# A change to a kernel

A Trainium2 kernel in raw Bass. Each change is traced through the code before it is run; then its result is given, and at the end why.

## The inputs

From the reference program:

~~~python
D_MODEL = 1024
BATCH = 1
SEQ = 128
DEPTH = 2
DEC_BATCH = 1
DEC_SEQ = 256
PAST_LEN = 128
GRID_W = 64
N_MIXERS = 2
N_RWKV_LAYERS = (DEPTH + 1) // 2
N_NA_LAYERS = DEPTH // 2
HEAD_DIM = 64
N_HEADS = D_MODEL // HEAD_DIM
DECAY_LORA = 64
ICLR_LORA = 64
GATE_LORA = 128
WIN_ROWS = 8
WIN_COLS = 16
N_GROUPS = 4
EXPERTS_PER_GROUP = 4
N_EXPERTS = N_GROUPS * EXPERTS_PER_GROUP
TOP_K_IN_GROUP = 2
D_EXPERT = 256
N_MOD = 6
NORM_EPS = 1e-6
GN_EPS = 64e-5
ATTN_BLOCK = 128
kernel_name = 'bidir_rwkv7_natten_hmoe_step'
~~~

The reference program's inputs, by name, type and shape:

~~~text
x_prompt: float32 [1, 128, 1024]
x_sample: float32 [1, 256, 1024]
c: float32 [1, 1024]
state_rwkv: float32 [1, 1, 2, 16, 64, 64]
cache_na_k: float32 [1, 1, 128, 16, 64]
cache_na_v: float32 [1, 1, 128, 16, 64]
c_ctx: float32 [1024]
norm_mix: float32 [2, 1024]
norm_ffn: float32 [2, 1024]
ada_w: float32 [2, 1024, 6144]
ada_b: float32 [2, 6144]
rwkv_mu: float32 [1, 6, 1024]
rwkv_w_r: float32 [1, 1024, 1024]
rwkv_w_k: float32 [1, 1024, 1024]
rwkv_w_v: float32 [1, 1024, 1024]
rwkv_w_o: float32 [1, 1024, 1024]
rwkv_w0: float32 [1, 2, 1024]
rwkv_w1: float32 [1, 2, 1024, 64]
rwkv_w2: float32 [1, 2, 64, 1024]
rwkv_a0: float32 [1, 2, 1024]
rwkv_a1: float32 [1, 2, 1024, 64]
rwkv_a2: float32 [1, 2, 64, 1024]
rwkv_g1: float32 [1, 1024, 128]
rwkv_g2: float32 [1, 128, 1024]
rwkv_k_k: float32 [1, 1024]
rwkv_k_a: float32 [1, 1024]
rwkv_r_k: float32 [1, 16, 64]
rwkv_lnx_g: float32 [1, 1024]
rwkv_lnx_b: float32 [1, 1024]
na_w_qkv: float32 [1, 1024, 3072]
na_w_o: float32 [1, 1024, 1024]
na_rpb: float32 [1, 16, 15, 31]
moe_w_grp: float32 [2, 1024, 4]
moe_b_grp: float32 [2, 4]
moe_w_exp: float32 [2, 1024, 16]
moe_b_exp: float32 [2, 16]
moe_w1: float32 [2, 16, 1024, 256]
moe_w3: float32 [2, 16, 1024, 256]
moe_w2: float32 [2, 16, 256, 1024]
final_norm: float32 [1024]
~~~

## The kernel

This version passes the check below. Parts that the changes do not touch are left out, as marked.

~~~python
from contextlib import ExitStack
import numpy as np
import concourse.bass as bass
from concourse import mybir
F32 = mybir.dt.float32
BF16 = mybir.dt.bfloat16
I32 = mybir.dt.int32
ALU = mybir.AluOpType
ACT = mybir.ActivationFunctionType
AX = mybir.AxisListType
P = 128
D = 1024
DC = D // P
CTX, LAT = 128, 256
T = CTX + LAT
NT = T // P
H, HD = 16, 64
# ... lines 18 to 25 stand in the diff
EPS, GN_EPS = 1e-6, 64e-5
GRID, ROWS = 64, LAT // 64
WIN_C = 16
BIG = 1e30
# ... lines 30 to 33 left out
S_Y, S_PF, S_PB, S_AF, S_AB, S_R, S_K, S_V, S_NKK = range(9)
NSLAB = 9
def constants():
# ... lines 37 to 52 left out
    earlier = s[:, None] < s[None, :]
# ... lines 54 to 58 left out
    for l in range(LEVELS + 1):
        m = 1 << l
        for d in range(2):
            early = [n for n in range(P) if (n // m) % 2 == d]
            for j, n in enumerate(early):
                for t in range(P):
                    level[t, d, l, j] = float(t // (2 * m) == n // (2 * m) and (t // m) % 2 != d)
    out["c_level"] = level.reshape(P, 2 * (LEVELS + 1) * HD)
    col = np.arange(GRID)
    start = np.clip(col - WIN_C // 2, 0, GRID - WIN_C)[:, None]
# ... lines 69 to 75 stand in the diff
        self.nc, self.a, self.ctx = nc, a, ctx
        self.taken = 0
        self.arrival = []
        self.used = {}
        self.overflow = [0] * OVER
        self.plan = []
        sb = self.sb
        self.slab = sb("slab", [P, NSLAB, SLAB])
        self.ring = sb("ring", [P, NS, PIECE])
        self.ws = sb("ws", [P, 9984])
        self.ident = sb("ident", [P, P])
# ... lines 87 to 94 left out
        self.epe = sb("epe", [P, 2, DC, NT])
        self.headsum = sb("headsum", [P, DC, H])
        self.causal = sb("causal", [P, 2, 2, P], BF16)
        self.level = sb("level", [P, 2, LEVELS + 1, HD], BF16)
# ... lines 99 to 105 stand in the diff
    def sb(self, name, shape, dt=F32):
        return self.ctx.enter_context(self.nc.sbuf_tensor(name, shape, dt))
    def sem(self, name):
        self.phase_sems.append(self.nc.alloc_semaphore(name=name))
# ... lines 110 to 126 left out
def add_pieces(k):
    a = k.a
    def whole(src, parts=DC):
# ... lines 130 to 142 left out
    def gate_out(slot):
        return [(k.ring[:, slot, 0:D], a["rwkv_g2"][0])]
    plan = [whole(cols(a["ada_w"][0], j)) for j in range(24)]
    plan += [lora_in, gate_in]
# ... lines 147 to 165 stand in the diff
    k.plan = plan
    raised = [0] * NS
    for n, piece in enumerate(plan):
        raised[n % NS] += 16 * len(piece(n % NS)) if piece else 0
        k.arrival.append(raised[n % NS])
def load_piece(k, eng, n, first=0):
# ... lines 172 to 178 stand in the diff
        eng.wait_ge(sem, value)
    for dst, src in k.plan[n](slot):
        eng.dma_start(dst, src).then_inc(k.ring_in[slot], 16)
def take_piece(k, eng, n):
    eng.wait_ge(k.ring_in[n % NS], k.arrival[n])
    return k.ring[:, n % NS, :]
def prefetch(k, eng, first, last):
    for n in range(first + NS, last + NS):
        load_piece(k, eng, n, first)
def piece_cols(w):
    return w.rearrange("p (c n) -> p c n", c=DC)
def load_tokens(k, eng, dst, sem):
    eng.dma_start(dst[:, 0, :], k.a["x_prompt"][0]).then_inc(sem, 16)
    eng.dma_start(dst[:, 1:NT, :], k.a["x_sample"][0].rearrange("(n p) d -> p n d", p=P)).then_inc(sem, 16)
def phase_inputs(k):
    nc, a = k.nc, k.a
    consts_in, vec_in, x_in = k.sem("consts_in"), k.sem("vec_in"), k.sem("x_in")
    vec_t, vec_ok, x_t, x_half = k.sem("vec_t"), k.sem("vec_ok"), k.sem("x_t"), k.sem("x_half")
    sig_c, masks_in = k.sem("sig_c"), k.sem("masks_in")
    rows = [k.ws[0:n, 128 * i:128 * i + 128] for i, n in enumerate((128, 48, 96))]
# ... lines 199 to 204 left out
    def _(block):
        @block.sync
        def _(sp):
            sp.dma_start(k.ident[:], a["c_ident"]).then_inc(consts_in, 16)
            rvecs = [("norm_mix", 0, 16), ("norm_ffn", 16, 16), ("final_norm", 32, 8), ("c", 40, 8), ("c_ctx", 48, 8),
                     ("rwkv_mu", 56, 48), ("rwkv_k_k", 104, 8), ("rwkv_k_a", 112, 8), ("rwkv_r_k", 120, 8)]
            for n, at, m in rvecs:
                sp.dma_start(rows[0][at:at + m, :], flat(a[n])).then_inc(vec_in, 16)
            for n, at, m in (("rwkv_w0", 0, 16), ("rwkv_a0", 16, 16), ("rwkv_lnx_g", 32, 8), ("rwkv_lnx_b", 40, 8)):
                sp.dma_start(rows[1][at:at + m, :], flat(a[n])).then_inc(vec_in, 16)
            sp.dma_start(rows[2], flat(a["ada_b"])).then_inc(vec_in, 16)
# ... lines 216 to 218 left out
        def _(act):
# ... lines 220 to 226 left out
            nc.scalar.activation(k.silu_c[:, :, 0:1], c2[:, :, 1:2], ACT.Silu).then_inc(sig_c, 1)
            nc.scalar.activation(k.silu_c[:, :, 1:2], c2[:, :, 0:1], ACT.Silu).then_inc(sig_c, 1)
            act.wait_ge(x_t, 4)
            nc.scalar.copy(x3[:, 4:8, :], k.psum[:, 4:8, 0:T]).then_inc(x_half, 1)
# ... lines 231 to 266 left out
def phase_ada(k, layer):
    nc = k.nc
    first = k.taken
    k.taken += 24
    multiplied, copied, turned, added = (k.sem(f"ada{layer}_{n}") for n in ("multiplied", "copied", "turned", "added"))
    rows = k.ws[0:2, 0:48 * P]
    acc = k.psum[:, NS, 0:96]
    @k.block()
    def _(block):
# ... lines 276 to 293 left out
        def _(sp):
            with sp.Fori(0, 3) as i:
                for u in range(NS):
                    sp.wait_ge(multiplied, NS * i + u + 1)
                    src = k.a["ada_w"][layer][:, bass.ds(256 * NS * i + 256 * (NS + u), 256)]
# ... lines 299 to 373 left out
    first = k.taken
# ... lines 375 to 466 left out
def phase_rwkv_rates(k):
    nc = k.nc
    first = k.taken
# ... lines 470 to 486 left out
    def _(block):
        @block.tensor
        def _(pe):
            w = take_piece(k, pe, first)
            def outer(i, src):
                for d in range(2):
                    rows = slice(HD * d, HD * d + HD)
                    for c in range(DC):
                        o = 16 * i + 8 * d + c
                        if c >= 3:
                            pe.wait_ge(z_read, o - 2)
                        elif i:
                            pe.wait_ge(z_read, 8 * (2 * i + d - 1))
                        nc.tensor.matmul(z_bank(d, c), w[rows, D * i + c * P:D * i + c * P + P], src[rows, :],
                                         start=True, stop=True).then_inc(z_done, 1)
# ... lines 502 to 587 left out
def phase_scan(k):
# ... lines 589 to 596 left out
    x_init, r_done, r_ok, u_done, u_ok, y_done, y_ok = (
        pair(n) for n in ("x_init", "r_done", "r_ok", "u_done", "u_ok", "y_done", "y_ok"))
# ... lines 599 to 605 left out
        n, after = TILE[step][d], TILE[min(step + 1, 2)][d]
# ... lines 607 to 642 left out
    def _(block):
        @block.tensor
        def _(pe):
# ... lines 646 to 653 left out
            for step in range(3):
                with pe.Fori(0, 2) as half:
                    for odd in range(2):
# ... lines 657 to 736 left out
                        for d, b in enumerate(D2):
                            if step < 2:
                                pe.wait_ge((s_copied, s_step)[step][d], (step + 1) * q + (step + 1))
                            for u in range(4):
                                e, c = u // 2, u % 2
                                rows = slice(64 * e, 64 * e + 64)
# ... lines 743 to 749 left out
        def _(act):
            def exps(d, q, n, odd):
# ... lines 752 to 754 left out
                ins = (exc, inc, inc) if d == 0 else (inc, exc, exc)
# ... lines 756 to 789 left out
        def _(dve):
# ... lines 791 to 812 left out
            def masked(step, q, d, i):
                b = D2[d]
                dve.wait_ge(a_done[d], at(step, q, 2, i + 1))
                src = k.psum[:, b.bank + 2 * i:b.bank + 2 * i + 2, :].rearrange("p e (c g t) -> p (e c) g t", c=2, g=2)
                dst = (b.ab, b.ak)[i].rearrange("p e c g t -> p (e c) g t")
# ... lines 818 to 826 left out
            for step in range(3):
                with dve.Fori(0, 2) as half:
                    for odd in range(2):
# ... lines 830 to 832 left out
                        for l in range(NL):
                            for d, b in enumerate(D2):
                                dve.wait_ge(t_done[d], at(step, q, NL, l + 1))
                                if l < 2:
                                    src = b.halves(k.psum[:, b.bank, :].rearrange("p (u t) -> p u t", u=4), l)[:, :, :, d, :]
                                else:
                                    src = k.psum[:, b.bank, 0:256].rearrange("p (u b m) -> p u b m", u=4, m=1 << l)
# ... lines 840 to 842 left out
                            for d, b in enumerate(D2):
                                early = b.halves(b.x, l)[:, :, :, d, :]
                                if l == 0:
                                    dve.wait_ge(x_init[d], at(step, q, 1, 1))
                                    dve.wait_ge(t_ok[d], at(step, q, NL, 1))
                                    src = b.t1.rearrange("p u (b m) -> p u b m", m=1)
                                else:
                                    dve.wait_ge(x_done[d], at(step, q, NL - 1, l))
                                    dve.wait_ge(x_ok[d], at(step, q, NL, l))
                                    src = k.psum[:, b.bank + 1, 0:256].rearrange("p (u b m) -> p u b m", u=4, m=1 << l)
# ... lines 853 to 871 left out
                        for d, b in enumerate(D2):
# ... lines 873 to 876 left out
                            for e in range(2):
                                rows = slice(64 * e, 64 * e + 64)
                                y = k.act3(S_Y)[rows, bass.ds(2 * q, 2), P * n:P * n + P]
                                src = k.psum[rows, b.bank + 3 * e, 0:256].rearrange("p (c t) -> p c t", c=2)
# ... lines 881 to 919 left out
        def _(sp):
            new = k.a["new_state"][0, 0]
            with sp.Fori(0, 4) as q:
                for d, b in enumerate(D2):
                    sp.wait_ge(s_copied[d], q + 1)
                    dst = new[d][bass.ds(4 * q, 4)]
# ... lines 926 to 934 left out
def phase_rwkv_out(k):
    nc = k.nc
    first = k.taken
# ... lines 938 to 951 left out
    def _(block):
# ... lines 953 to 1017 left out
        def _(pool):
            for g in range(4):
                nc.gpsimd.tensor_tensor(tb[:, 2 * g:2 * g + 2, :], af[:, 2 * g:2 * g + 2, :], ab[:, 2 * g:2 * g + 2, :], ALU.add).then_inc(rates_sum, 1)
        @block.scalar
        def _(act):
            for c in range(DC):
# ... lines 1024 to 1027 left out
                nc.scalar.copy(af[:, c, :], k.psum[:, 3 + c % 2, 0:T]).then_inc(bonus_read, 1)
            act.wait_ge(var_eps, 1)
            nc.scalar.activation(root, var, ACT.Sqrt).then_inc(var_root, 1)
            for c in range(DC):
                act.wait_ge(x_turned, c + 1)
                nc.scalar.copy(x[:, c, :], k.psum[:, 3 + c % 2, 0:T]).then_inc(x_read, 1)
# ... lines 1034 to 1038 left out
        def _(dve):
            nc.vector.tensor_scalar(omka2, k.omka[:], 2.0, None, ALU.mult).then_inc(omka2_ok, 1)
            dve.wait_ge(omka2_ok, 1)
            for c in range(DC):
                dve.wait_ge(mean_done, c + 1)
                nc.vector.scalar_tensor_tensor(y[:, c, :], k.psum[:, c % 2, 0:T], -1.0 / HD, y[:, c, :], ALU.mult, ALU.add).then_inc(less_mean, 1)
                dve.wait_ge(rates_sum, c // 2 + 1)
                nc.vector.tensor_scalar(tb[:, c, :], tb[:, c, :], k.vec[:, V_KA + c:V_KA + c + 1], omka2[:, c:c + 1],
                                        ALU.mult, ALU.add).then_inc(bonus_a, 1)
# ... lines 1048 to 1057 left out
            nc.vector.tensor_scalar(var, k.psum[0:H, 2, 0:T], 1.0 / HD, GN_EPS, ALU.mult, ALU.add).then_inc(var_eps, 1)
            dve.wait_ge(var_root, 1)
            nc.vector.reciprocal(rstd, root).then_inc(rstd_ok, 1)
            for c in range(DC + 1):
# ... lines 1062 to 1064 left out
                if c:
                    b = c - 1
                    dve.wait_ge(y_affine, b + 1)
                    nc.vector.tensor_tensor(y[:, b, :], y[:, b, :], af[:, b, :], ALU.add).then_inc(y_bonus, 1)
# ... lines 1069 to 1075 left out
def load_router(k, layer, eng, sem):
    a = k.a
    w, bias = k.ws[:, 0:DC * 20].rearrange("p (c n) -> p c n", c=DC), k.ws[:, 160:180]
    for n, lo, hi in (("grp", 0, 4), ("exp", 4, 20)):
# ... lines 1080 to 1086 stand in the diff
             "placed", "listed")
    logit_done, step, exps, rows_turned, rows_read, rows_out, chosen, ranked, placed, listed = (
        k.sem(f"router{layer}_{n}") for n in names)
    h, rows = k.act3(h_slab), k.tok3(S_R)
    w = k.ws[:, 0:DC * 20].rearrange("p (c n) -> p c n", c=DC)
# ... lines 1092 to 1097 stand in the diff
        v = k.ws[:, at[0]:at[0] + n]
        at[0] += n
        names = "abc"[:len(shape)]
        return v if len(shape) == 1 else v.rearrange(f"p ({' '.join(names)}) -> p {' '.join(names)}",
                                                     **dict(zip(names, shape)))
    lg, gmax, rel, gexp, gsum, one_g, top = buf(NT, 20), buf(NT), buf(NT, 4), buf(NT, 4), buf(NT), buf(NT, 4), buf(NT)
    sel, le, m1, d1, one1, d2, m2, one2, e2 = (buf(NT, 4, 4), buf(NT, 4), buf(NT), buf(NT, 4), buf(NT, 4), buf(NT, 4),
                                               buf(NT), buf(NT, 4), buf(NT))
    den, t4 = buf(NT), buf(NT, 4)
    at[0] = 1200
    pick = buf(2, NT, NE)
# ... lines 1109 to 1115 stand in the diff
        return v.unsqueeze(2).to_broadcast([P, NT, n])
    @k.block()
    def _(block):
        @block.sync
        def _(sp):
            for n in range(NT):
                sp.wait_ge(rows_read, 2 * n + 2)
                sp.dma_start(a["h_rows"][P * n:P * n + P, :], rows[:, n, :]).then_inc(rows_out, 16)
            sp.wait_ge(rows_out, 16 * NT)
        @block.tensor
        def _(pe):
# ... lines 1127 to 1130 left out
            for n in range(NT):
                for g in range(2):
                    i = 2 * n + g
                    if i >= 4:
                        pe.wait_ge(rows_read, i - 3)
# ... lines 1136 to 1139 left out
            for n in range(NT):
                for m in range(n + 1):
                    nc.tensor.matmul(k.psum[:, 7, NE * n:NE * n + NE], k.causal[:, 0, 0, :] if m == n else ones,
                                     both[:, NE * m:NE * m + NE], start=m == 0, stop=m == n)
            for m in range(NT):
                last = nc.tensor.matmul(k.psum[:, 7, 3 * NE:4 * NE], ones, both[:, NE * m:NE * m + NE], start=m == 0, stop=m == NT - 1)
# ... lines 1146 to 1158 stand in the diff
            nc.scalar.activation(e2, m2, ACT.Exp).then_inc(exps, 1)
        @block.gpsimd
        def _(pool):
            nc.gpsimd.memset(ones, 1.0).then_inc(chosen, 1)
        @block.vector
        def _(dve):
            n = [0]
            def then(ins):
                n[0] += 1
                ins.then_inc(step, 1)
                dve.wait_ge(step, n[0])
# ... lines 1170 to 1191 left out
            for i, one in enumerate((one1, one2)):
                then(nc.vector.tensor_tensor(pick[:, i].rearrange("p n (g j) -> p n g j", g=NG),
                                             one_g.unsqueeze(3).to_broadcast([P, NT, 4, 4]),
                                             one.unsqueeze(2).to_broadcast([P, NT, 4, 4]), ALU.mult))
# ... lines 1196 to 1204 stand in the diff
                                         over_at.unsqueeze(1).to_broadcast([P, OVER, NE]), ALU.is_ge))
# ... lines 1206 to 1215 stand in the diff
            then(nc.vector.tensor_tensor(blk, blk, part, ALU.mult))
            then(nc.vector.tensor_tensor(blk, blk, count[:, 0:NE].unsqueeze(1).to_broadcast([P, NT, NE]), ALU.add))
            for src, dst in ((pos, pos_f), (blk, blk_f)):
                for i in range(2):
# ... lines 1220 to 1237 stand in the diff
            then(nc.vector.scalar_tensor_tensor(den, e2, 1.0, gsum, ALU.add, ALU.mult))
# ... lines 1239 to 1434 stand in the diff
    weighed, summed, y_turned, x_added = (k.sem(f"moe{layer}_{n}") for n in ("weighed", "summed", "y_turned", "x_added"))
    got = [k.tok3(S_R), k.tok3(S_PF)]
    x = k.act3(x_slab)
    weight = k.ws[:, WEIGHT_AT:WEIGHT_AT + 2 * NT].rearrange("p (k n) -> p k n", k=2)
    @k.block()
    def _(block):
        @block.gpsimd
        def _(pool):
            for n in range(NT):
                for i in range(2):
                    nc.gpsimd.indirect_dma_start(got[i][:, n, :], None, a["y_rows"],
                                                 bass.IndirectOffsetOnAxis(ap=k.slots[:, NT * i + n:NT * i + n + 1], axis=0)).then_inc(fetched[n], 16)
# ... lines 1447 to 1455 left out
        def _(dve):
            for n in range(NT):
# ... lines 1458 to 1460 left out
                nc.vector.scalar_tensor_tensor(got[1][:, n, :], got[1][:, n, :], weight[:, 1, n:n + 1], got[0][:, n, :],
                                               ALU.mult, ALU.add).then_inc(summed, 1)
# ... lines 1463 to 1465 left out
def phase_qkv(k):
    nc, a = k.nc, k.a
    first = k.taken
    k.taken += 12
    proj, read_out, kt_done, kt_ok, stored = (k.sem("qkv_" + n) for n in ("done", "read", "kt_done", "kt_ok", "stored"))
    padded, rpb_in, pad_out, cap_in, bias_in, capped = (
        k.sem("bias_" + n) for n in ("padded", "rpb_in", "pad_out", "cap_in", "in", "capped"))
    q_lat = k.sem("q_lat_ok")
    ctx_in, kc_done, kc_ok = (k.sem("ctx_" + n) for n in ("in", "kc_done", "kc_ok"))
# ... lines 1475 to 1486 left out
    def _(block):
# ... lines 1488 to 1524 left out
        def _(act):
# ... lines 1526 to 1531 left out
            for half in range(2):
                for e in range(6):
                    row = e + 5 - half
                    src = bass.AP(tensor=a["scratch"].tensor, offset=row * P, ap=[[1, GRID], [15 * P, H], [1, GRID]])
# ... lines 1536 to 1548 left out
        def _(dve):
# ... lines 1550 to 1554 left out
            for g in range(4):
                part = bias[:, 4 * g:4 * g + 4].rearrange("p h e n -> p (h e) n")
# ... lines 1557 to 1559 left out
def phase_attention(k):
# ... lines 1561 to 1568 left out
    LK = LAT + CTX
    UNITS = [(0, 1), (1, 1), (0, 0), (0, 2), (1, 2), (1, 0)]
# ... lines 1571 to 1573 left out
    turned = [k.ws[:, 4096 + LK * i:4096 + LK * i + (LK if n else CTX)] for i, (e, n) in enumerate(UNITS)]
    neg_max, total, inverse = (k.ws[:, 8000 + 8 * i:8006 + 8 * i] for i in range(3))
    def passes(eng, one):
        one(0, 0, first=True)
# ... lines 1578 to 1584 left out
    def _(block):
        @block.tensor
        def _(pe):
            def scores(c, odd, i):
                e, n = UNITS[i]
                qs, ks, kcs = sets[odd]
                rows = slice(64 * e, 64 * e + 64)
# ... lines 1592 to 1608 left out
            def one(c, odd, first=False, last=False):
                for i, (e, n) in enumerate(UNITS):
# ... lines 1611 to 1613 left out
                    for j in range(3 if n else 1):
                        ins = nc.tensor.matmul(k.psum[:, 6 + i % 2, P * j:P * j + P], probs[i][:, P * j:P * j + P], k.ident[:],
# ... lines 1616 to 1642 left out
        def _(act):
            def exponents(c, i):
                act.wait_ge(m_ok, 6 * c + (i + 1))
                src = probs[i] if UNITS[i][1] else k.psum[:, i, 0:CTX]
# ... lines 1647 to 1657 left out
        def _(dve):
            def maxima(c, i):
                e, n = UNITS[i]
                src = k.psum[:, i, :]
# ... lines 1662 to 1692 left out
    first = k.taken
# ... lines 1694 to 1732 left out
def phase_store(k, y_slab, out_slab):
    nc = k.nc
    turned, read_out, stored = (k.sem("store_" + n) for n in ("turned", "read", "stored"))
    y, out = k.act3(y_slab), k.tok3(out_slab)
    @k.block()
    def _(block):
# ... lines 1739 to 1746 left out
        def _(dve):
            for n in range(NT):
                for g in range(2):
                    dve.wait_ge(turned, 2 * n + g + 1)
                    nc.vector.tensor_copy(out[:, n, 512 * g:512 * g + 512], k.psum[:, 2 * n + g, :]).then_inc(read_out, 1)
        @block.sync
        def _(sp):
            for n in range(NT):
                sp.wait_ge(read_out, 2 * n + 2)
                dst = k.a["y_prompt"][0] if n == 0 else k.a["y_sample"][0, P * (n - 1):P * n, :]
                sp.dma_start(dst, out[:, n, :]).then_inc(stored, 16)
# ... lines 1758 to 1795 left out
def kernel(**inputs):
# ... lines 1797 to 1800 left out
    given = {n: np.ascontiguousarray(inputs[n]) for n in INPUTS}
    for n, x in {**given, **constants()}.items():
        arrays[n] = x
        a[n] = nc.dram_tensor(n, x.shape, F32, kind="ExternalInput").ap()
# ... lines 1805 to 1811 stand in the diff
    got = run_bass_kernel_spmd(nc, [arrays], core_ids=[0]).results[0]
    return tuple(got[n] for n, _ in OUTPUTS)
~~~

## The check

Each version is built for the chip and then run in the instruction-level simulator with its race detector on. The run must end, and the outputs must be finite and agree with the reference within bounds. A version can fail by a data race, a semaphore race, a deadlock, NaN or inf, wrong values, a read of memory that it has not written, or a refusal by the build. The simulator fills memory that was never written with NaN and refuses most reads of bytes that still belong to an earlier tile.

## Change 1, to the kernel above

~~~diff
--- before.py
+++ after.py
@@ -18,8 +18,11 @@
 NS = 6
 PIECE = 2048
 NE, DE = 16, 256
-OVER = 2 * T // (P + 1)
+BT = 64
+OVER = 2 * T // (BT + 1)
 BLOCKS = NE + OVER
+PAIRS = (BLOCKS + 1) // 2
+THRESHOLDS = T // BT - 1
 NG, EPG = 4, 4
 LEVELS = 6
 DECAY = float(np.exp(-0.5))
@@ -69,7 +72,8 @@
     cap = np.where((col[None] >= start) & (col[None] < start + WIN_C), 3e38, -BIG)
     out["c_cap"] = np.concatenate([cap[::-1], cap[::-1]])
     out["c_order"] = np.tile(np.arange(EPG, 0, -1.0), (P, NT)).reshape(P, NT * EPG)
-    out["c_count"] = np.concatenate([np.tile(s, (P, 1)), s[:, None] + P * np.arange(NT)], 1)
+    out["c_count"] = np.concatenate([np.tile(s, (P, 1)), s[:, None] + P * np.arange(NT),
+                                     np.tile(BT * np.arange(1.0, THRESHOLDS + 1), (P, 1))], 1)
     return {k: np.ascontiguousarray(v, dtype=np.float32) for k, v in out.items()}
 class Kernel:
     def __init__(self, nc, a, ctx):
@@ -99,7 +103,7 @@
         self.ones16 = sb("ones16", [P, P + NT * NE], BF16)
         self.slots = self.slab[:, S_K, DC * T:DC * T + 2 * NT].bitcast(I32)
         self.overflow_expert = self.slab[:, S_K, DC * T + 8:DC * T + 8 + OVER].bitcast(I32)
-        self.block_tokens = self.slab[:, S_V, DC * T:DC * T + BLOCKS].bitcast(I32)
+        self.block_tokens = self.slab[:, S_V, DC * T:DC * T + PAIRS].bitcast(I32)
         self.psum = ctx.enter_context(nc.psum_tensor("psum", [P, 8, 512], F32))
         self.ring_in = [nc.alloc_semaphore(name=f"ring_in{i}") for i in range(NS)]
         self.phase_sems = []
@@ -147,19 +151,18 @@
     for n in ("rwkv_w_r", "rwkv_w_k", "rwkv_w_v"):
         plan += [whole(cols(a[n][0], j)) for j in range(4)]
     plan += [lora_out] + [None] * NS + [gate_out] + [whole(cols(a["rwkv_w_o"][0], j)) for j in range(4)] + [None] * 4
-    def block_piece(name, layer, b, parts):
+    def block_piece(name, layer, b):
         def piece(slot):
             e = b if b < NE else bass.ds(k.overflow[b - NE], 1)
             src = a[name][layer][e] if b < NE else a[name][layer][e].rearrange("e r n -> (e r) n")
-            return [(k.ring[:, slot, :].rearrange("p (c n) -> p c n", c=parts), src.rearrange("(c p) n -> p c n", p=P))]
+            return [(k.ring[:, slot, :], src.rearrange("(p c) n -> p (c n)", p=P))]
         return piece
     def experts(layer):
-        w1, w3, w2 = ([block_piece(n, layer, b, parts) for b in range(BLOCKS)]
-                      for n, parts in (("moe_w1", DC), ("moe_w3", DC), ("moe_w2", 2)))
-        out = [w1[0], w3[0]]
-        for b in range(BLOCKS):
-            out += ([w1[b + 1], w3[b + 1]] if b + 1 < BLOCKS else []) + [w2[b]]
-        return out + [None] * 3
+        out = []
+        for p in range(PAIRS):
+            blocks = range(2 * p, min(2 * p + 2, BLOCKS))
+            out += [block_piece(n, layer, b) for n in ("moe_w1", "moe_w3", "moe_w2") for b in blocks]
+        return out + [None] * (NS * PAIRS - len(out))
     plan += experts(0) + [whole(cols(a["ada_w"][1], j)) for j in range(24)]
     plan += [whole(cols(a["na_w_qkv"][0], j)) for j in range(12)]
     plan += [whole(cols(a["na_w_o"][0], j)) for j in range(4)] + [None] * 2 + experts(1)
@@ -172,7 +175,7 @@
     if n >= len(k.plan) or k.plan[n] is None:
         return
     slot, before = n % NS, n - NS
-    if before >= first and k.plan[before] is None:
+    while before >= first and k.plan[before] is None:
         before -= NS
     if before >= first and before in k.used:
         sem, value = k.used[before]
@@ -1080,7 +1083,7 @@
         eng.dma_start(w[:, :, lo:hi], a["moe_w_" + n][layer].rearrange("(c p) n -> p c n", p=P)).then_inc(sem, 16)
         eng.dma_start(bias[:, lo:hi], a["moe_b_" + n][layer].partition_broadcast(P)).then_inc(sem, 16)
     eng.dma_start(k.ws[:, 180:192], a["c_order"]).then_inc(sem, 16)
-    eng.dma_start(k.ws[:, 1024:1024 + P + NT], a["c_count"]).then_inc(sem, 16)
+    eng.dma_start(k.ws[:, 1024:1024 + P + NT + THRESHOLDS], a["c_count"]).then_inc(sem, 16)
 def phase_router(k, layer, h_slab):
     nc, a = k.nc, k.a
     names = ("logit_done", "step", "exps", "rows_turned", "rows_read", "rows_out", "chosen", "ranked",
@@ -1092,6 +1095,7 @@
     bias, order = k.ws[:, 160:180], k.ws[:, 180:192].rearrange("p (n j) -> p n j", n=NT)
     count = k.ws[:, 1024:1024 + P]
     token = k.ws[:, 1024 + P:1024 + P + NT]
+    bound = k.ws[:, 1024 + P + NT:1024 + P + NT + THRESHOLDS]
     at = [192]
     def buf(*shape):
         n = int(np.prod(shape))
@@ -1109,7 +1113,8 @@
     rank, high, blk, pos, part = (buf(NT, NE) for _ in range(5))
     over, over_sum, over_at, flags = buf(NE), buf(NE), buf(NE), buf(OVER, NE)
     found, slot_f, blk_f, pos_f = buf(OVER), buf(2, NT), buf(2, NT), buf(2, NT)
-    in_pos, in_blk = buf(2 * NT, P), buf(2 * NT, BLOCKS)
+    in_pos, in_blk = buf(2 * NT, BT), buf(2 * NT, 2 * PAIRS)
+    beyond, passed = buf(NE, THRESHOLDS), buf(NT * NE, THRESHOLDS)
     both, ones = k.ones16[:, P:P + NT * NE], k.ones16[:, 0:P]
     weight = k.ws[:, WEIGHT_AT:WEIGHT_AT + 2 * NT].rearrange("p (k n) -> p k n", k=2)
     def wide(v, n=4):
@@ -1146,13 +1151,16 @@
             last.then_inc(ranked, 1)
             pe.wait_ge(placed, 2)
             for i in range(2 * NT):
-                last = nc.tensor.matmul(k.psum[:, 0, 0:BLOCKS], in_pos[:, i, :], in_blk[:, i, :], start=i == 0, stop=i == 2 * NT - 1)
+                for g in range(2):
+                    last = nc.tensor.matmul(k.psum[BT * g:BT * g + BT, 0, 0:PAIRS], in_pos[:, i, :], in_blk[:, i, g::2],
+                                            start=i == 0, stop=i == 2 * NT - 1)
             last.then_inc(listed, 1)
         @block.scalar
         def _(act):
             for i in range(2 * NT):
                 act.wait_ge(rows_turned, i + 1)
-                nc.scalar.copy(rows[:, i // 2, 512 * (i % 2):512 * (i % 2) + 512], k.psum[:, 3 + i % 4, :]).then_inc(rows_read, 1)
+                nc.scalar.copy(rows[:, i // 2, :].rearrange("t (c p) -> t p c", c=DC)[:, 64 * (i % 2):64 * (i % 2) + 64, :],
+                               k.psum[:, 3 + i % 4, :].rearrange("t (p c) -> t p c", c=DC)).then_inc(rows_read, 1)
             act.wait_ge(step, 3)
             nc.scalar.activation(gexp, rel, ACT.Exp).then_inc(exps, 1)
             act.wait_ge(step, SECOND)
@@ -1196,9 +1204,9 @@
             nc.vector.tensor_tensor(both.rearrange("p (n e) -> p n e", n=NT), pick[:, 0], pick[:, 1], ALU.add).then_inc(chosen, 1)
             dve.wait_ge(ranked, 1)
             total = k.psum[:, 7, 3 * NE:4 * NE]
-            then(nc.vector.tensor_scalar(over, total, float(P) + 0.5, None, ALU.is_ge))
-            then(nc.vector.tensor_scalar(over_at, total, 2.0 * P + 0.5, None, ALU.is_ge))
-            then(nc.vector.tensor_tensor(over, over, over_at, ALU.add))
+            then(nc.vector.tensor_tensor(beyond, total.unsqueeze(2).to_broadcast([P, NE, THRESHOLDS]),
+                                         bound.unsqueeze(1).to_broadcast([P, NE, THRESHOLDS]), ALU.is_gt))
+            then(nc.vector.tensor_reduce(over, beyond, AX.X, ALU.add))
             then(nc.vector.tensor_tensor_scan(over_sum, over, over, 0.0, ALU.add, ALU.max))
             then(nc.vector.tensor_tensor(over_at, over_sum, over, ALU.subtract))
             then(nc.vector.tensor_tensor(flags, count[:, 0:OVER].unsqueeze(2).to_broadcast([P, OVER, NE]),
@@ -1206,10 +1214,12 @@
             then(nc.vector.tensor_reduce(found, flags, AX.X, ALU.add))
             then(nc.vector.tensor_scalar(k.overflow_expert[:], found, -1.0, None, ALU.add))
             then(nc.vector.tensor_copy(rank, k.psum[:, 7, 0:NT * NE].rearrange("p (n e) -> p n e", n=NT)))
-            then(nc.vector.tensor_scalar(part, rank, float(P), None, ALU.is_ge))
-            then(nc.vector.tensor_scalar(high, rank, 2.0 * P, None, ALU.is_ge))
-            then(nc.vector.tensor_tensor(high, high, part, ALU.add))
-            then(nc.vector.scalar_tensor_tensor(pos, high, -float(P), rank, ALU.mult, ALU.add))
+            flat_rank, flat_high = (v.rearrange("p n e -> p (n e)") for v in (rank, high))
+            then(nc.vector.tensor_tensor(passed, flat_rank.unsqueeze(2).to_broadcast([P, NT * NE, THRESHOLDS]),
+                                         bound.unsqueeze(1).to_broadcast([P, NT * NE, THRESHOLDS]), ALU.is_ge))
+            then(nc.vector.tensor_reduce(flat_high, passed, AX.X, ALU.add))
+            then(nc.vector.tensor_scalar(part, rank, float(BT), None, ALU.is_ge))
+            then(nc.vector.scalar_tensor_tensor(pos, high, -float(BT), rank, ALU.mult, ALU.add))
             then(nc.vector.tensor_scalar(over_sum, over_at, NE - 1.0, None, ALU.add))
             then(nc.vector.tensor_tensor(over_sum, over_sum, count[:, 0:NE], ALU.subtract))
             then(nc.vector.tensor_tensor(blk, high, over_sum.unsqueeze(1).to_broadcast([P, NT, NE]), ALU.add))
@@ -1220,18 +1230,18 @@
                     then(nc.vector.tensor_tensor(part, pick[:, i], src, ALU.mult))
                     then(nc.vector.tensor_reduce(dst[:, i], part, AX.X, ALU.add))
             pf, bf = pos_f.rearrange("p k n -> p (k n)"), blk_f.rearrange("p k n -> p (k n)")
-            then(nc.vector.tensor_tensor(in_blk, count[:, 0:BLOCKS].unsqueeze(1).to_broadcast([P, 2 * NT, BLOCKS]),
-                                         bf.unsqueeze(2).to_broadcast([P, 2 * NT, BLOCKS]), ALU.is_equal))
+            then(nc.vector.tensor_tensor(in_blk, count[:, 0:2 * PAIRS].unsqueeze(1).to_broadcast([P, 2 * NT, 2 * PAIRS]),
+                                         bf.unsqueeze(2).to_broadcast([P, 2 * NT, 2 * PAIRS]), ALU.is_equal))
             for i in range(2):
                 both_n = in_blk[:, NT * i:NT * i + NT, :]
-                ins = nc.vector.tensor_tensor(both_n, both_n, token.unsqueeze(2).to_broadcast([P, NT, BLOCKS]), ALU.mult)
+                ins = nc.vector.tensor_tensor(both_n, both_n, token.unsqueeze(2).to_broadcast([P, NT, 2 * PAIRS]), ALU.mult)
                 if i:
                     ins.then_inc(placed, 1)
                 else:
                     then(ins)
-            nc.vector.tensor_tensor(in_pos, count.unsqueeze(1).to_broadcast([P, 2 * NT, P]),
-                                    pf.unsqueeze(2).to_broadcast([P, 2 * NT, P]), ALU.is_equal).then_inc(placed, 1)
-            then(nc.vector.scalar_tensor_tensor(slot_f.rearrange("p k n -> p (k n)"), bf, float(P), pf, ALU.mult, ALU.add))
+            nc.vector.tensor_tensor(in_pos, count[:, 0:BT].unsqueeze(1).to_broadcast([P, 2 * NT, BT]),
+                                    pf.unsqueeze(2).to_broadcast([P, 2 * NT, BT]), ALU.is_equal).then_inc(placed, 1)
+            then(nc.vector.scalar_tensor_tensor(slot_f.rearrange("p k n -> p (k n)"), bf, float(BT), pf, ALU.mult, ALU.add))
             then(nc.vector.tensor_copy(k.slots[:], slot_f.rearrange("p k n -> p (k n)")))
             dve.wait_ge(exps, 2)
             then(nc.vector.tensor_reduce(gsum, gexp, AX.X, ALU.add))
@@ -1239,196 +1249,151 @@
             then(nc.vector.reciprocal(weight[:, 0], den))
             then(nc.vector.tensor_tensor(weight[:, 1], weight[:, 0], e2, ALU.mult))
             dve.wait_ge(listed, 1)
-            then(nc.vector.tensor_copy(k.block_tokens[:], k.psum[:, 0, 0:BLOCKS]))
+            then(nc.vector.tensor_copy(k.block_tokens[:], k.psum[:, 0, 0:PAIRS]))
 SECOND = 17
 WEIGHT_AT = 1184
 def phase_moe(k, layer):
     nc, a = k.nc, k.a
     first = k.taken
-    k.taken += 66
-    names = ("gathered0", "gathered1", "y_out0", "y_out1", "turned", "turn_read", "h_done", "silu_ok", "hid_ok", "y_done", "y_half0", "y_half1")
-    gathered0, gathered1, y_out0, y_out1, turned, turn_read, h_done, silu_ok, hid_ok, y_done, y_half0, y_half1 = (
+    k.taken += NS * PAIRS
+    names = ("gathered0", "gathered1", "y_out0", "y_out1", "turned", "turn_read", "h_done", "silu_ok", "hid_ok", "flipped", "flip_ok",
+             "y_done", "y_half0", "y_half1")
+    gathered0, gathered1, y_out0, y_out1, turned, turn_read, h_done, silu_ok, hid_ok, flipped, flip_ok, y_done, y_half0, y_half1 = (
         k.sem(f"moe{layer}_{n}") for n in names)
     gathered, y_out = (gathered0, gathered1), (y_out0, y_out1)
     rows = [k.slab[:, S_R, D * i:D * i + D] for i in range(2)]
     cols_ = [k.slab[:, S_PF, D * i:D * i + D].rearrange("p (c s) -> p c s", c=DC) for i in range(2)]
     ys = [k.slab[:, S_PB, D * i:D * i + D] for i in range(2)]
-    silu = [k.ws[:, 2048 + 256 * i:2304 + 256 * i].rearrange("p (f s) -> p f s", f=2) for i in range(2)]
-    hid = [k.ws[:, 3072 + 256 * i:3328 + 256 * i].rearrange("p (f s) -> p f s", f=2) for i in range(2)]
-    def w1_at(b):
-        return 3 * b - 1 if b else 0
-    def w3_at(b):
-        return 3 * b if b else 1
-    def w2_at(b):
-        return 3 * b + 4 if b < BLOCKS - 1 else 3 * BLOCKS - 1
-    LOOPS = (BLOCKS - 5) // 2
+    silu, hid, turned_hid = ([k.ws[:, at + 256 * i:at + 256 * i + 256] for i in range(2)] for at in (2048, 3072, 4096))
+    def groups(p):
+        return range(min(2, BLOCKS - 2 * p))
+    def parts(p):
+        return BT * len(groups(p))
+    def piece_at(p, kind, g):
+        return first + NS * p + kind * len(groups(p)) + g
     @k.block()
     def _(block):
         @block.tensor
         def _(pe):
-            def arrived(i, place):
-                pe.wait_ge(k.ring_in[place % NS], i * 16 + k.arrival[first + place])
-                return k.ring[:, place % NS, :]
-            def turn(i, b):
-                pe.wait_ge(gathered[b % 2], 16 * i + 16 * (b // 2 + 1))
-                if b:
-                    pe.wait_ge(turn_read, 4 * i + 2 * b)
+            def turn(p):
+                n = parts(p)
+                pe.wait_ge(gathered[p % 2], 16 * (p // 2 + 1))
+                if p:
+                    pe.wait_ge(turn_read, 2 * p)
                 for c in range(DC):
-                    last = nc.tensor.transpose(k.psum[:, c // 4, P * (c % 4):P * (c % 4) + P],
-                                               rows[b % 2][:, P * c:P * c + P], k.ident[:])
+                    last = nc.tensor.transpose(k.psum[:, c // 4, P * (c % 4):P * (c % 4) + n],
+                                               rows[p % 2][0:n, P * c:P * c + P], k.ident[0:n, 0:n])
                 last.then_inc(turned, 1)
-            def inner(i, b):
-                w1, w3 = piece_cols(arrived(i, w1_at(b))), piece_cols(arrived(i, w3_at(b)))
-                pe.wait_ge(turn_read, 4 * i + (2 * b + 2))
-                if b >= 2:
-                    pe.wait_ge(hid_ok, 2 * i + (b - 1))
-                for j, w in enumerate((w1, w3)):
-                    for f in range(2):
-                        for c in range(DC):
-                            last = nc.tensor.matmul(k.psum[:, 2 + b % 2, P * (2 * j + f):P * (2 * j + f) + P],
-                                                    w[:, c, P * f:P * f + P], cols_[b % 2][:, c, :], start=c == 0, stop=c == DC - 1)
-                last.then_inc(h_done, 1)
-            def outer(i, b):
-                w2 = arrived(i, w2_at(b)).rearrange("p (f n) -> p f n", f=2)
-                pe.wait_ge(hid_ok, 2 * i + (b + 1))
-                if b >= 2:
-                    pe.wait_ge(y_half0, 2 * i + (b - 1))
-                    pe.wait_ge(y_half1, 2 * i + (b - 1))
+            def inner(p):
+                pe.wait_ge(turn_read, 2 * p + 2)
+                if p >= 2:
+                    pe.wait_ge(hid_ok, p - 1)
+                for kind in range(2):
+                    w = [piece_cols(take_piece(k, pe, piece_at(p, kind, g))) for g in groups(p)]
+                    for c in range(DC):
+                        for g in groups(p):
+                            last = nc.tensor.matmul(k.psum[BT * g:BT * g + BT, 2 + p % 2, DE * kind:DE * kind + DE],
+                                                    cols_[p % 2][:, c, BT * g:BT * g + BT], w[g][:, c, :],
+                                                    start=c == 0, stop=c == DC - 1)
+                    last.then_inc(h_done, 1)
+                    for g in groups(p):
+                        k.used[piece_at(p, kind, g)] = (h_done, 2 * p + kind + 1)
+            def flip(p):
+                n = parts(p)
+                pe.wait_ge(hid_ok, p + 1)
+                if p >= 2:
+                    pe.wait_ge(flip_ok, p - 1)
+                for f in range(2):
+                    at = 256 * (p % 2) + P * f
+                    last = nc.tensor.transpose(k.psum[:, 4, at:at + n], hid[p % 2][0:n, P * f:P * f + P], k.ident[0:n, 0:n])
+                last.then_inc(flipped, 1)
+            def outer(p):
+                w = [take_piece(k, pe, piece_at(p, 2, g)).rearrange("p (f n) -> p f n", f=2) for g in groups(p)]
+                pe.wait_ge(flip_ok, p + 1)
+                if p:
+                    pe.wait_ge(y_half0, p)
+                    pe.wait_ge(y_half1, p)
                 for half in range(2):
                     for f in range(2):
-                        last = nc.tensor.matmul(k.psum[:, 4 + 2 * (b % 2) + half, :], hid[b % 2][:, f, :],
-                                                w2[:, f, 512 * half:512 * half + 512], start=f == 0, stop=f == 1)
-                last.then_inc(y_done, 1)
-            turn(0, 0)
-            inner(0, 0)
-            turn(0, 1)
-            inner(0, 1)
-            turn(0, 2)
-            outer(0, 0)
-            inner(0, 2)
-            turn(0, 3)
-            outer(0, 1)
-            with pe.Fori(0, LOOPS) as i:
-                inner(i, 3)
-                turn(i, 4)
-                outer(i, 2)
-                inner(i, 4)
-                turn(i, 5)
-                outer(i, 3)
-            inner(0, BLOCKS - 2)
-            turn(0, BLOCKS - 1)
-            outer(0, BLOCKS - 3)
-            inner(0, BLOCKS - 1)
-            outer(0, BLOCKS - 2)
-            outer(0, BLOCKS - 1)
-            for b in range(BLOCKS):
-                k.used[first + w1_at(b)] = k.used[first + w3_at(b)] = (h_done, b + 1)
-                k.used[first + w2_at(b)] = (y_done, b + 1)
+                        for g in groups(p):
+                            last = nc.tensor.matmul(k.psum[BT * g:BT * g + BT, 5 + half, :],
+                                                    turned_hid[p % 2][:, P * f + BT * g:P * f + BT * g + BT],
+                                                    w[g][:, f, 512 * half:512 * half + 512], start=f == 0, stop=f == 1)
+                    last.then_inc(y_done, 1)
+                for g in groups(p):
+                    k.used[piece_at(p, 2, g)] = (y_done, 2 * p + 2)
+            turn(0)
+            for p in range(PAIRS):
+                inner(p)
+                if p + 1 < PAIRS:
+                    turn(p + 1)
+                flip(p)
+                outer(p)
         @block.sync
         def _(sp):
             k.overflow = [sp.value_load(k.overflow_expert[0:1, j:j + 1], min_val=0, max_val=NE - 1) for j in range(OVER)]
-            body = [(6, "moe_w3", 2, [(h_done, 1)]), (7, "moe_w2", 1, [(h_done, 1), (y_done, 0)]),
-                    (8, "moe_w1", 3, [(h_done, 2)]), (9, "moe_w3", 3, [(h_done, 2)]),
-                    (10, "moe_w2", 2, [(y_done, 1)]), (11, "moe_w1", 4, [(h_done, 3)])]
-            def load(i, waits, place, name, e):
-                for sem, value in waits:
-                    sp.wait_ge(sem, i * 2 + value)
-                src = a[name][layer][bass.ds(2 * i + e, 1)].rearrange("e r n -> (e r) n").rearrange("(c p) n -> p c n", p=P)
-                dst = k.ring[:, place % NS, :].rearrange("p (c n) -> p c n", c=2 if name == "moe_w2" else DC)
-                sp.dma_start(dst, src).then_inc(k.ring_in[place % NS], 16)
-            for place, name, e, waits in body:
-                load(0, waits[:1], place, name, e)
-            with sp.Fori(0, 5) as i:
-                for place, name, e, waits in body:
-                    sp.wait_ge(h_done, 1)
-                    load(i, [(sem, value + 2) for sem, value in waits], place, name, e + 2)
-            prefetch(k, sp, first + 36, first + 66)
+            prefetch(k, sp, first, first + NS * PAIRS)
         @block.gpsimd
         def _(pool):
-            def put(b):
-                pool.wait_ge(y_half0, b + 1)
-                pool.wait_ge(y_half1, b + 1)
-                pool.dma_start(a["y_rows"][P * b:P * b + P, :], ys[b % 2]).then_inc(y_out[b % 2], 16)
-            for b in range(BLOCKS):
-                if b >= 2:
-                    pool.wait_ge(turned, b - 1)
-                nc.gpsimd.indirect_dma_start(rows[b % 2], None, a["h_rows"],
-                                             bass.IndirectOffsetOnAxis(ap=k.block_tokens[:, b:b + 1], axis=0)).then_inc(gathered[b % 2], 16)
-                if b >= 4:
-                    put(b - 4)
-            for b in range(BLOCKS - 4, BLOCKS):
-                put(b)
-            pool.wait_ge(y_out0, 16 * ((BLOCKS + 1) // 2))
-            pool.wait_ge(y_out1, 16 * (BLOCKS // 2))
+            def put(p):
+                n = parts(p)
+                pool.wait_ge(y_half0, p + 1)
+                pool.wait_ge(y_half1, p + 1)
+                pool.dma_start(a["y_rows"][P * p:P * p + n, :], ys[p % 2][0:n, :]).then_inc(y_out[p % 2], 16)
+            for p in range(PAIRS):
+                n = parts(p)
+                if p >= 2:
+                    pool.wait_ge(turned, p - 1)
+                nc.gpsimd.indirect_dma_start(rows[p % 2][0:n, :], None, a["h_rows"],
+                                             bass.IndirectOffsetOnAxis(ap=k.block_tokens[0:n, p:p + 1], axis=0)).then_inc(gathered[p % 2], 16)
+                if p >= 3:
+                    put(p - 3)
+            for p in range(PAIRS - 3, PAIRS):
+                put(p)
+            pool.wait_ge(y_out0, 16 * ((PAIRS + 1) // 2))
+            pool.wait_ge(y_out1, 16 * (PAIRS // 2))
         @block.scalar
         def _(act):
-            def turn_out(i, b):
-                act.wait_ge(turned, 2 * i + (b + 1))
-                if b >= 2:
-                    act.wait_ge(h_done, 2 * i + (b - 1))
+            def turn_out(p):
+                n = parts(p)
+                act.wait_ge(turned, p + 1)
+                if p >= 2:
+                    act.wait_ge(h_done, 2 * p - 2)
                 for g in range(2):
-                    nc.scalar.copy(cols_[b % 2][:, 4 * g:4 * g + 4, :], k.psum[:, g, :].rearrange("p (c s) -> p c s", c=4)).then_inc(turn_read, 1)
-            def gate(i, b):
-                act.wait_ge(h_done, 2 * i + (b + 1))
-                if b >= 2:
-                    act.wait_ge(hid_ok, 2 * i + (b - 1))
-                nc.scalar.activation(silu[b % 2], k.psum[:, 2 + b % 2, 0:2 * P].rearrange("p (f s) -> p f s", f=2),
-                                     ACT.Silu).then_inc(silu_ok, 1)
-            def store(i, b):
-                act.wait_ge(y_done, 2 * i + (b + 1))
-                if b >= 2:
-                    act.wait_ge(y_out[b % 2], 16 * i + 16 * (b // 2))
-                nc.scalar.copy(ys[b % 2][:, 0:512], k.psum[:, 4 + 2 * (b % 2), :]).then_inc(y_half0, 1)
-            turn_out(0, 0)
-            gate(0, 0)
-            turn_out(0, 1)
-            gate(0, 1)
-            turn_out(0, 2)
-            store(0, 0)
-            gate(0, 2)
-            turn_out(0, 3)
-            store(0, 1)
-            with act.Fori(0, LOOPS) as i:
-                gate(i, 3)
-                turn_out(i, 4)
-                store(i, 2)
-                gate(i, 4)
-                turn_out(i, 5)
-                store(i, 3)
-            gate(0, BLOCKS - 2)
-            turn_out(0, BLOCKS - 1)
-            store(0, BLOCKS - 3)
-            gate(0, BLOCKS - 1)
-            store(0, BLOCKS - 2)
-            store(0, BLOCKS - 1)
+                    nc.scalar.copy(cols_[p % 2][:, 4 * g:4 * g + 4, 0:n],
+                                   k.psum[:, g, :].rearrange("p (c s) -> p c s", c=4)[:, :, 0:n]).then_inc(turn_read, 1)
+            turn_out(0)
+            for p in range(PAIRS):
+                n = parts(p)
+                act.wait_ge(h_done, 2 * p + 1)
+                if p >= 2:
+                    act.wait_ge(hid_ok, p - 1)
+                nc.scalar.activation(silu[p % 2][0:n], k.psum[0:n, 2 + p % 2, 0:DE], ACT.Silu).then_inc(silu_ok, 1)
+                if p + 1 < PAIRS:
+                    turn_out(p + 1)
+                act.wait_ge(y_done, 2 * p + 1)
+                if p >= 2:
+                    act.wait_ge(y_out[p % 2], 16 * (p // 2))
+                nc.scalar.copy(ys[p % 2][0:n, 0:512], k.psum[0:n, 5, :]).then_inc(y_half0, 1)
         @block.vector
         def _(dve):
-            def hidden(i, b):
-                dve.wait_ge(silu_ok, 2 * i + (b + 1))
-                if b >= 2:
-                    dve.wait_ge(y_done, 2 * i + (b - 1))
-                nc.vector.tensor_tensor(hid[b % 2], silu[b % 2], k.psum[:, 2 + b % 2, 2 * P:4 * P].rearrange("p (f s) -> p f s", f=2),
-                                        ALU.mult).then_inc(hid_ok, 1)
-            def store(i, b):
-                dve.wait_ge(y_done, 2 * i + (b + 1))
-                if b >= 2:
-                    dve.wait_ge(y_out[b % 2], 16 * i + 16 * (b // 2))
-                nc.vector.tensor_copy(ys[b % 2][:, 512:D], k.psum[:, 5 + 2 * (b % 2), :]).then_inc(y_half1, 1)
-            hidden(0, 0)
-            hidden(0, 1)
-            store(0, 0)
-            hidden(0, 2)
-            store(0, 1)
-            with dve.Fori(0, LOOPS) as i:
-                hidden(i, 3)
-                store(i, 2)
-                hidden(i, 4)
-                store(i, 3)
-            hidden(0, BLOCKS - 2)
-            store(0, BLOCKS - 3)
-            hidden(0, BLOCKS - 1)
-            store(0, BLOCKS - 2)
-            store(0, BLOCKS - 1)
+            for p in range(PAIRS):
+                n = parts(p)
+                dve.wait_ge(silu_ok, p + 1)
+                dve.wait_ge(h_done, 2 * p + 2)
+                if p >= 2:
+                    dve.wait_ge(flipped, p - 1)
+                nc.vector.tensor_tensor(hid[p % 2][0:n].rearrange("s (f q) -> s q f", f=2), silu[p % 2][0:n].rearrange("s (q f) -> s q f", f=2),
+                                        k.psum[0:n, 2 + p % 2, DE:2 * DE].rearrange("s (q f) -> s q f", f=2), ALU.mult).then_inc(hid_ok, 1)
+                dve.wait_ge(flipped, p + 1)
+                if p >= 2:
+                    dve.wait_ge(y_done, 2 * p - 2)
+                nc.vector.tensor_copy(turned_hid[p % 2].rearrange("q (f s) -> q f s", f=2)[:, :, 0:n],
+                                      k.psum[:, 4, 256 * (p % 2):256 * (p % 2) + 256].rearrange("q (f s) -> q f s", f=2)[:, :, 0:n]).then_inc(flip_ok, 1)
+                dve.wait_ge(y_done, 2 * p + 2)
+                if p >= 2:
+                    dve.wait_ge(y_out[p % 2], 16 * (p // 2))
+                nc.vector.tensor_copy(ys[p % 2][0:n, 512:D], k.psum[0:n, 6, :]).then_inc(y_half1, 1)
 def phase_moe_out(k, layer, x_slab):
     nc, a = k.nc, k.a
     fetched = [k.sem(f"moe{layer}_fetched{n}") for n in range(NT)]
@@ -1805,7 +1770,7 @@
     for n, shape in OUTPUTS:
         a[n] = nc.dram_tensor(n, shape, F32, kind="ExternalOutput").ap()
     a["h_rows"] = nc.dram_tensor("h_rows", (T, D), F32, kind="Internal").ap()
-    a["y_rows"] = nc.dram_tensor("y_rows", (BLOCKS * P, D), F32, kind="Internal").ap()
+    a["y_rows"] = nc.dram_tensor("y_rows", (PAIRS * P, D), F32, kind="Internal").ap()
     a["scratch"] = nc.dram_tensor("scratch", (H, 15, P), F32, kind="Internal").ap()
     with ExitStack() as ctx:
         program(nc, a, ctx)
~~~

### Trace

1. Hunks in order.
- Constants: `BT=64`, `OVER=768//65=11`, `BLOCKS=27`, `PAIRS=14`, `THRESHOLDS=5`.
- `c_count` gains 5 columns (64 to 320).
- `block_tokens` becomes 14 columns.
- `experts` gives 6 pieces per pair, with "(p c)" row order.
- `load_piece` changes `if` to `while`.
- `load_router` writes ws 1024:1160.
- Router buffers: `bound`, `in_pos` (6x64), `in_blk` (6x28), `beyond`, `passed`.
- PE lists tokens in PSUM bank 0, by 64-partition halves; ScalarE writes `rows` permuted.
- VectorE: `over`, `high`, `pos`, slots by `BT`.
- `phase_moe` is rewritten: banks 0-1 turn, 2-3 inner, 4 flip, 5-6 outer; semaphores `h_done`, `y_done` count two per pair, `flipped` and `flip_ok` are new.
- `y_rows` has 14*128 rows.

2. Router space. `count` to `bound` ends at 1160 and `weight` sits at 1184:1190. From 1200: 96 + 240 + (48+176) + (11+18) + 384 + 168 + 80 + 240 = 1461, so the end is 2661, inside ws (9984). `overflow_expert` ends at DC*T+19; the old `block_tokens` reached DC*T+21 in an equally long slab. Closed.

3. Can 11 overflow blocks fall short? An expert with n assignments needs floor((n-1)/64) extra blocks, so 12 extra blocks would take more than 12*64 = 768 assignments; 768//65 = 11. `beyond` counts total > 64k for k=1..5, enough for n up to 384. `total` is the only PSUM input, `bound` is in SBUF, so the operands are legal. For rank >= 64, `blk` = high + over_at + 15 - e + e, which is 16 + over_at at high=1. `found - 1` stays within 0..15. The slot is 64*blk + pos, and pair row 128p + 64g + pos is the same number. Closed.

4. Who writes `high`? `flat_high` is a view of `high`, written by the reduce inside `then`, before `pos` and `blk` read it. `SECOND = 17` refers to work before `pick`, and no `then` was added there. Closed.

5. Token list. `k.psum[BT * g:BT * g + BT, 0, 0:PAIRS]` interleaves two accumulation groups in bank 0. g=0 covers quadrants 0-1 and g=1 quadrants 2-3. The Trainium skill's PSUM page scopes a start's clearing to the bank times the written quadrants, so neither group clears the other. `in_blk[:, i, g::2]` has 14 columns for each g. Block 27 matches nothing, giving zeros; the last gather takes only 64 rows. Closed.

6. Row order. Source j = 8p+c of half h is feature 512h+8p+c; it lands at column c*128 + 64h + p. Chunk c, partition p' thus holds feature 8p'+c. The weight view "(p c) n" puts row 8p+c at partition p, chunk c. For w2, `hid` holds at f*128+q the hidden unit 2q+f, and w2's row 2p+f is at partition p, part f. Both products match.

7. Piece ring. 84 entries per layer: `k.taken += NS * PAIRS` is 6*14. Pair 0 is places 0..5 and pair 13 is 78, 79, 80 then three None. `piece_at(13, kind, 0)` gives 78+kind. For n=first+87, before is 81 (None), and the `while` steps to 75, w1's or w3's place of pair 12, whose `k.used` was set in the tensor function above the sync one. The first MoE place is 54, then ada 138, qkv 162, w_o 174, experts 180, all multiples of 6. Slots stay aligned for the `Fori` in ada. Closed.

8. Gather and turn. Gather p waits `turned >= p-1`, covering turn(p-2), the last reader of `rows[p%2]`. p=2 needs 1. turn(p) waits `turn_read >= 2p`: both halves of pair p-1 are copied out of banks 0-1. `cols_[p%2]` is rewritten after `h_done >= 2p-2`, the end of inner(p-2). At p=13 that is 24. Closed.

9. Inner against ScalarE. For p=0 the PE runs kind 0: 16 matmuls into bank 2, columns 0:256, both partition halves, then `last.then_inc(h_done, 1)` makes 1. Without any wait on ScalarE it goes on to kind 1: matmuls into `k.psum[BT * g:BT * g + BT, 2 + p % 2, DE * kind:DE * kind + DE]`, still bank 2, columns 256:512. ScalarE does `act.wait_ge(h_done, 2 * p + 1)`, i.e. 1, then reads `k.psum[0:n, 2 + p % 2, 0:DE]`: bank 2, partitions 0:128.
Is there a wait that keeps kind 1 away from this read? Between the two kinds the PE meets only `take_piece` for w3, a wait on `k.ring_in`, satisfied by a load and not by Silu. `hid_ok >= p-1` stands before kind 0 and concerns pair p-2. At p=5 bank 3 sees the same: `h_done` reaches 11, Silu reads, while 16 kind-1 matmuls write. At p=13 (n=64) the last 8 matmuls meet the read likewise. The columns are disjoint, but the PSUM page says a TensorE write and a ScalarE read of one bank and quadrant at one time collide whatever the columns. The removed code raised `h_done` only after both products, so its gate read a finished bank. This is an unordered pair.

10. Does the kind-1 start damage the kind-0 values? It clears only bits, not data, and kind 0 is complete. Values are kept; the hazard is the simultaneous access alone.

11. VectorE in the same bank: `dve.wait_ge(h_done, 2 * p + 2)` and `silu_ok >= p+1` put its read after kind 1 and after Silu. inner(p+2) waits `hid_ok >= p+1`. Closed.

12. Flip in bank 4, shared by both parities. flip(p) could meet VectorE's copy of pair p-1, but outer(p-1) on the PE already waited `flip_ok >= p`. Closed. `turned_hid[p%2]` is rewritten after `y_done >= 2p-2`, the end of outer(p-2).

13. Outer: half 0 is in bank 5, half 1 in bank 6. ScalarE reads 5 on `y_done >= 2p+1` while the PE writes 6, different banks. Next use waits `y_half0` and `y_half1 >= p`. `ys[p%2]` waits `y_out >= 16*(p//2)`; put(p-2) comes in Pool's iteration p+1, after a gather that needs only turn(p-1), so no cycle. Final waits: 7 puts each, 112 and 112. Closed.

14. Weighing. The arithmetic, layouts, ring and other handshakes hold. What stands is step 9: from the first pair on, ScalarE's Silu read and the PE's w3 matmuls touch the same PSUM bank and quadrants, and the w3 load wait is the only thing between them. Eleven `value_load`s on the sync engine are a lesser doubt, for which the Trainium skill states no limit. The forecast is a PSUM bank conflict in banks 2 and 3, with some chance that the detector compares only bytes.

Verdict before the run: it fails with a data race (chance of passing: 27 in 100).

### Result

The version failed with a data race.

~~~text
PsumBankConflict: PSUM bank conflict (core 0): Activation READ(psum) and the earlier PE WRITE(psum) both use PSUM bank 2, partitions 0-31, and nothing orders them: the earlier instruction is PE instruction #3665 and engine Activation is only synchronized with PE instructions through #3656.
Prior Instruction I-7593 :  PE Matmult out=[dt.float32@psum_set+1280:[[4096, 64], [1, 256]]] in=[dt.float32@ring_set+5120:[[12288, 128], [1, 256]], dt.float32@slab_set+3608:[[27864, 128], [1, 64]]] start_tensor_calc=False stop_tensor_calc=False tile_size=(128, 64) tile_position=(0, 0) 
Current Instruction I-8848 : ACT Activation wait:S[moe0_h_done]>=1 out=[dt.float32@ws_set+2048:[[9984, 128], [1, 256]]] in=[dt.float32@psum_set+1024:[[4096, 128], [1, 256]], 0, 1, 0] func=ActivationFunctionType.Silu  update:S[moe0_silu_ok]++1
~~~

## Trying a fix

Step 9 found this. The prior write at psum+1280 is bank 2, column 256, kind 1 of pair 0. Silu at psum+1024 is synchronized only through #3656, not #3665, because it waits `moe0_h_done` >= 1. Its wait must count kind 1, as VectorE's does.

~~~diff
--- before.py
+++ after.py
@@ -1366,5 +1366,5 @@
             for p in range(PAIRS):
                 n = parts(p)
-                act.wait_ge(h_done, 2 * p + 1)
+                act.wait_ge(h_done, 2 * p + 2)
                 if p >= 2:
                     act.wait_ge(hid_ok, p - 1)
~~~

At `2 * p + 2` both products have left the bank before Silu reads it, and inner(p+2) returns only after `hid_ok`. No cycle appears: kind 1 needs a loaded w3 and `turn_read`, which ScalarE has already raised for pair p. Counts and space are unchanged, and banks 5 and 6 stay separate. The remaining risk is a fault hidden behind this first-pair stop, in the last half pair, the ring or the second layer. Chance of passing: 85 in 100.

The patched version passed the check.

The run confirms that Silu after both products satisfies the check; the patched version was not run on a chip. The patch cures the fault: in a shared bank and quadrant the read has to be ordered against both writes, and here it follows both. The wait need not count kind 1, as the try says: a PE wait on `silu_ok` between the two kinds would also order the pair. It gives up the overlap of Silu with kind 1 of the same pair. The raise of `h_done` after kind 0 still serves the ring, where it frees the w1 pieces.

## Why change 1 failed

The rule that decides the case is in the Trainium skill's PSUM page: a TensorE write and a ScalarE read may not meet in one bank and 32-partition quadrant, whatever columns they use. The removed `inner` protected these lines by raising `h_done` once, after both products.

A chip's results could be wrong when the two accesses overlap in time: the PSUM page measured a TensorE write against a ScalarE read in one bank and quadrant as `PSUM_COLLISION`, mostly with wrong data for the reader.

The trace in hindsight. The forecast before the run was right, and step 9 decided it: it named the lines, the bank and the engines. The result settles the doubt in step 14 that "the detector compares only bytes": for these two engines' accesses to PSUM it works by bank and partitions. The eleven `value_load`s did not stop the build of the failing version, and the patched version keeps them and passes. Step 12's ordering of bank 4 by the wait in `outer(p-1)` holds. Step 4 rested in part on left-out lines for the count behind `SECOND`. The trace named no second fault, and the run of the patched version showed none.

To carry over. When a semaphore that was raised once after two products is raised after each, check whether the reader it releases shares a PSUM bank and quadrant with the product still being written, even in disjoint columns.
